# A change to a kernel

A Trainium2 kernel in Tile. Each change is traced through the code before it is run; then its result is given, and at the end why.

## The inputs

From the reference program:

~~~python
D_MODEL = 1024
BATCH = 1
SEQ = 256
DEPTH = 2
GRID_W = 64
N_GROUPS = 4
GROUP_W = D_MODEL // N_GROUPS
NA_HEADS = 4
NA_HEAD_DIM = GROUP_W // NA_HEADS
WIN_H = 8
WIN_W = 16
RWKV_HEADS = 4
RWKV_HEAD_DIM = GROUP_W // RWKV_HEADS
DECAY_LORA = 32
AAA_LORA = 32
GATE_LORA = 64
LN_X_EPS = 64e-5
POOL_GROUPS = 4
POOL_CH = GROUP_W // POOL_GROUPS
POOL_WINDOWS = (2, 4, 8, 16)
CONV_K = 3
FFN_DIM = 7 * D_MODEL // 2
N_EXPERTS = 8
TOP_K = 2
EXPERT_FFN = 7 * D_MODEL // 2
MOE_BLOCK = 256
N_DENSE = (DEPTH + 1) // 2
N_MOE = DEPTH // 2
RMS_EPS = 1e-6
RW_SHIFT_W = 3 * GROUP_W + DECAY_LORA + AAA_LORA
IN_W = 3 * GROUP_W + RW_SHIFT_W + GATE_LORA + GROUP_W + 3 * GROUP_W
kernel_name = 'hybrid_parallel_groups_encoder'
_drawn_inputs = setup_inputs
def setup_inputs(seed: int = 0) -> dict:
    key = jax.random.key(seed)
    keys = iter(jax.random.split(key, 32))
    def nrm(shape, std):
        return std * jax.random.normal(next(keys), shape, jnp.float32)
    def unif(shape, lo, hi):
        return jax.random.uniform(next(keys), shape, jnp.float32, lo, hi)
    G, L = GROUP_W, DEPTH
    return {
        'x': nrm((BATCH, SEQ, D_MODEL), 1.0),
        'c': nrm((BATCH, D_MODEL), 1.0),
        'ada_w': nrm((L, D_MODEL, 6 * D_MODEL), 0.5 * D_MODEL ** -0.5),
        'ada_b': nrm((L, 6 * D_MODEL), 0.02),
        'norm_g': 1.0 + nrm((L, 4, D_MODEL), 0.05),
        'w_in': nrm((L, D_MODEL, IN_W), D_MODEL ** -0.5),
        'w_out': nrm((L, N_GROUPS * G, D_MODEL), (N_GROUPS * G) ** -0.5),
        'na_rpb': nrm((L, NA_HEADS, 2 * WIN_H - 1, 2 * WIN_W - 1), 0.05),
        'rw_mu': unif((L, 2, RW_SHIFT_W), 0.0, 1.0),
        'rw_w0': unif((L, 2, G), -6.0, -1.0),
        'rw_w2': nrm((L, 2, DECAY_LORA, G), 0.5 * DECAY_LORA ** -0.5),
        'rw_a0': nrm((L, 2, G), 0.1),
        'rw_a2': nrm((L, 2, AAA_LORA, G), 0.5 * AAA_LORA ** -0.5),
        'rw_k_k': 0.85 + nrm((L, G), 0.05),
        'rw_k_a': 1.0 + nrm((L, G), 0.05),
        'rw_r_k': nrm((L, RWKV_HEADS, RWKV_HEAD_DIM), 0.1),
        'rw_lnx_w': 1.0 + nrm((L, G), 0.05),
        'rw_lnx_b': nrm((L, G), 0.02),
        'rw_g2': nrm((L, GATE_LORA, G), GATE_LORA ** -0.5),
        'pool_w': nrm((L, POOL_GROUPS, POOL_CH, POOL_CH), POOL_CH ** -0.5),
        'pool_scale': 1.0 + nrm((L, G), 0.1),
        'conv_w': nrm((L, CONV_K, G), CONV_K ** -0.5),
        'ffn_w1': nrm((N_DENSE, D_MODEL, FFN_DIM), D_MODEL ** -0.5),
        'ffn_w3': nrm((N_DENSE, D_MODEL, FFN_DIM), D_MODEL ** -0.5),
        'ffn_w2': nrm((N_DENSE, FFN_DIM, D_MODEL), FFN_DIM ** -0.5),
        'router_w': nrm((N_MOE, D_MODEL, N_EXPERTS), D_MODEL ** -0.5),
        'moe_w1': nrm((N_MOE, N_EXPERTS, D_MODEL, EXPERT_FFN), D_MODEL ** -0.5),
        'moe_w3': nrm((N_MOE, N_EXPERTS, D_MODEL, EXPERT_FFN), D_MODEL ** -0.5),
        'moe_w2': nrm((N_MOE, N_EXPERTS, EXPERT_FFN, D_MODEL), EXPERT_FFN ** -0.5),
    }
def setup_inputs(seed=0):
    import zlib
    import numpy as np
    out = dict(_drawn_inputs(seed))
    spreads = {}
    factors = {'na_rpb': 5.584, 'rw_w2': 4.566, 'rw_a0': 2.911, 'rw_lnx_w': 3.311, 'rw_lnx_b': 8.0}
    for name, (base, spread) in spreads.items():
        noise = np.random.default_rng([zlib.crc32(name.encode()), seed]).standard_normal(out[name].shape)
        drawn = base * np.exp(spread * noise) if base else spread * noise
        out[name] = __import__('jax').numpy.asarray(drawn.astype(out[name].dtype))
    for name, factor in factors.items():
        out[name] = (out[name] * factor).astype(out[name].dtype)
    return out
~~~

## The kernel

This version passes the check below. Parts that the changes do not touch are left out, as marked.

~~~python
from contextlib import ExitStack
import numpy as np
import concourse.bass as bass
import concourse.tile as tile
from concourse import mybir
from concourse._compat import with_exitstack
F32 = mybir.dt.float32
F32R = mybir.dt.float32r
U8 = mybir.dt.uint8
I32 = mybir.dt.int32
BF = mybir.dt.bfloat16
U32 = mybir.dt.uint32
AF = mybir.ActivationFunctionType
OP = mybir.AluOpType
AX = mybir.AxisListType
PSUM = bass.MemoryType.PSUM
T = 256
D = 1024
KB = D // 128
RMS_EPS = 1e-6
LN_X_EPS = 64e-5
DECAY = -0.6065306597126334
NE = 8
FFN_IT = 14
EXP_IT = 7
WINDOWS = (2, 4, 8, 16)
SH_M, SC_M, GT_M, SH_F, SC_F, GT_F = range(6)
_PC = [("mu", 14), ("w0", 4), ("a0", 4), ("kk", 2), ("ka", 2), ("rk", 2), ("lnw", 2), ("lnb", 2),
       ("ps", 2), ("cw", 6), ("ng", 32), ("ab", 48)]
PCO = {}
# ... lines 31 to 34 left out
NPC = _o
_CST = [("ident", 128), ("i2", 64), ("bones", 128), ("bones64", 128), ("m1s", 256), ("m1i", 128), ("m3", 256),
        ("iota", 128), ("it8", 8), ("tris", 128),
        ("ones", 128)]
CSO = {}
# ... lines 40 to 43 left out
NCST = _o
NLV = 5
NSLOT = 46
FRONT = (36, 52)
FILL = (0, 1, 1)
WV = (26, 5)
# ... lines 50 to 61 left out
    same = h[:, None] == h[None]
# ... lines 63 to 72 left out
        lo = np.clip(tt - w // 2, 0, T)
        hi = np.clip(tt - w // 2 + w, 0, T)
# ... lines 75 to 85 left out
        sb, tb = s[:, None] // b, t2[None] // b
# ... lines 87 to 93 left out
def kernel_body(ctx, tc, x, cc, cst, cst2, msk, ada, pcol, lora, poolw, rpb, win, winl, wout,
# ... lines 95 to 97 left out
    per = ctx.enter_context(tc.tile_pool(name="per", bufs=1))
    wp = ctx.enter_context(tc.tile_pool(name="wp", bufs=2))
    psum = ctx.enter_context(tc.tile_pool(name="psum", bufs=4, space=PSUM))
    def pa(name="pa"):
        return psum.tile([128, 512], F32, name=name, tag="A", bufs=4)
    def pb(name="pb"):
        return psum.tile([128, 512], F32, name=name, tag="B", bufs=4)
    cs = per.tile([128, NCST], F32, name="cs")
    mk = per.tile([128, (NLV + 1) * 256], U8, name="mk")
    xr = per.tile([128, 2, D], F32, name="xr")
    cB = per.tile([128, D], F32, name="cB")
    pcs = [per.tile([128, NPC], F32, name=f"pcs{l}") for l in range(2)]
    mods = [per.tile([128, 6, KB], F32, name=f"mods{l}") for l in range(2)]
    gcol = [per.tile([128, 4, KB], F32, name=f"gcol{l}") for l in range(2)]
    epsc = per.tile([128, 3], F32, name="epsc")
    gtB = per.tile([128, D], F32, name="gtB")
    rt = per.tile([128, KB * NE + 128], F32, name="rt")
    identr = per.tile([128, 128], F32R, name="identr")
    trisb = per.tile([128, 128], BF, name="trisb")
    onesb = per.tile([128, 128], BF, name="onesb")
    nc.sync.dma_start(cB, bass.AP(tensor=cc.tensor, offset=cc.offset, ap=[[0, 128], [1, D]]))
    pool.dma_start(xr, x)
    act.dma_start(cs, cst)
# ... lines 121 to 126 left out
    def C(n):
        o, w = CSO[n]
        return cs[:, o:o + w]
    ident = C("ident")
    act.activation(identr, ident, AF.Copy)
    act.activation(trisb, C("tris"), AF.Copy)
    act.activation(onesb, C("ones"), AF.Copy)
    def P(l, n, i=0, w=1):
        return pcs[l][:, PCO[n] + i:PCO[n] + i + w]
    act.activation(cB, cB, AF.Silu)
    def mm(o, a, b, start=True, stop=True):
        pe.matmul(o, a, b, start=start, stop=stop)
    def mm3(o, ah, al, bh, bl, start, stop):
        pe.matmul(o, ah, bh, start=start, stop=False)
        pe.matmul(o, ah, bl, start=False, stop=False)
        pe.matmul(o, al, bh, start=False, stop=stop)
    NR, NH = 3, 2
    xw = {"pool": None, "r": 0, "h": 0, "nr": 0, "nh": 0, "front": iter(())}
    def slot(kind, base, extra, tag, dt, name):
        xw[kind] += 1
        if xw["pool"] is not None and xw[kind] % (base + extra) >= base:
            return xw["pool"].tile([128, 2048], dt, name=name, tag="x" + tag, bufs=extra)
        return wp.tile([128, 2048], dt, name=name, tag=tag, bufs=base)
    def raw_chunk(src, w=2048):
        raw = next(xw["front"], None)
        if raw is None:
            raw = slot("r", NR, xw["nr"], "raw", F32, "raw")
        nc.sync.dma_start(raw[:, :w], src)
        return raw
    def chunk(src, w=2048):
        raw = raw_chunk(src, w)
        hi = slot("h", NH, xw["nh"], "hi", F32R, "whi")
        xw["h"] -= 1
        lo = slot("h", NH, xw["nh"], "lo", F32R, "wlo")
        act.activation(hi[:, :w], raw[:, :w], AF.Copy)
        dve.tensor_sub(lo[:, :w], raw[:, :w], hi[:, :w].bitcast(F32))
        return hi, lo
    def extra(st, nr, nh):
        xw.update(pool=st.enter_context(tc.tile_pool(name="xw", bufs=1, reuse_waits="tile")), r=0, h=0, nr=nr, nh=nh)
        st.callback(lambda: xw.update(pool=None))
    def split(hi, lo, src):
        act.activation(hi, src, AF.Copy)
        dve.tensor_sub(lo, src, hi.bitcast(F32))
    def bcast_col(dst, col, mk_=None):
        for hf in range(2):
            p = (mk_ or pb)("bc")
            for j in range(4):
                mm(p[:, j * 128:(j + 1) * 128],
                   col[:, 4 * hf + j:4 * hf + j + 1].to_broadcast([128, 128]), ident)
            act.activation(dst[:, hf * 512:(hf + 1) * 512], p, AF.Copy)
    def ada_chunk(l, v, ch):
        raw = raw_chunk(ada[l, v, ch])
        js = slice(2 * ch, 2 * ch + 2)
        for j in range(2):
            k = 2 * ch + j
            w = raw[:, j * D:(j + 1) * D]
            dve.tensor_tensor_reduce(w, w, cB, scale=1.0, scalar=P(l, "ab", v * KB + k), op0=OP.mult, op1=OP.add,
                                     accum_out=mods[l][:, v, k:k + 1])
        if v in (SC_M, SC_F):
            w = 0 if v == SC_M else 2
            dve.scalar_tensor_tensor(gcol[l][:, w, js], mods[l][:, v, js], 1.0, P(l, "ng", w * KB + 2 * ch, 2),
                                     op0=OP.add, op1=OP.mult)
        if v in (GT_M, GT_F):
            w = 1 if v == GT_M else 3
            dve.tensor_mul(gcol[l][:, w, js], mods[l][:, v, js], P(l, "ng", w * KB + 2 * ch, 2))
    def ada_vec(l, v):
        for ch in range(4):
            ada_chunk(l, v, ch)
    NOSYNC = mybir.DependencyInfo(mybir.DependencyClass.NoSync, mybir.DependencyReason.DATA)
    pin = {"last": None, "pl": None}
    def use_lnexp():
        pl = act.preload_act_table_set("natural_log_exp_and_others")
        if pin["last"] is not None:
            tc.add_manual_dep(pl.ins, pin["last"].ins.name, NOSYNC, reason="table set after its last user")
        pin["pl"] = pl
    def after_pl(i):
        if pin["pl"] is not None:
            tc.add_manual_dep(i.ins, pin["pl"].ins.name, NOSYNC, reason="table set before its first user")
            pin["pl"] = None
        return i
    def other_set(i):
        pin["last"] = i
    def rsqrt_of(dst, src, scale, eps):
        after_pl(act.activation(dst, src, AF.Ln, scale=scale, bias=eps))
        act.activation(dst, dst, AF.Exp, scale=-0.5)
    def rstd_of(parts):
        n = len(parts[0])
        ss = per.tile([128, 2, 2], F32, name="ss", tag="ss", bufs=2)
        rs = per.tile([128, 2], F32, name="rs", tag="rs", bufs=2)
        for tb in range(2):
            for i, ap in enumerate(parts[tb]):
                j = per.tile([128, D], BF, name="junk", tag="junk", bufs=1)
                act.activation(j[:, :ap.shape[-1]], ap, AF.Square, accum_out=ss[:, tb, i:i + 1])
        if n == 2:
            dve.tensor_add(rs, ss[:, :, 0], ss[:, :, 1])
            rsqrt_of(rs, rs, 1.0 / D, epsc[:, 0:1])
        else:
            rsqrt_of(rs, ss[:, :, 0], 1.0 / D, epsc[:, 0:1])
        return rs
    HALF = [slice(0, 512), slice(512, 1024)]
    def x_halves():
        return [[xr[:, tb, h] for h in HALF] for tb in range(2)]
    def h_transposed(l, w, v_sh, al):
        HH, HL = [], []
        rs = rstd_of(x_halves())
        dg = per.tile([128, 2, 128], F32, name="dg", tag="dg", bufs=1)
        for tb in range(2):
            dve.tensor_scalar(dg[:, tb, :], ident, rs[:, tb:tb + 1], None, op0=OP.mult)
        for k2 in range(KB // 2):
            p = pb("ht").rearrange("p (j t) -> p j t", j=2)
            for j in range(2):
                k = 2 * k2 + j
                for tb in range(2):
                    mm(p[:, j, tb * 128:(tb + 1) * 128], xr[:, tb, k * 128:(k + 1) * 128], dg[:, tb, :])
            hf = al("hf")
            for j in range(2):
                k = 2 * k2 + j
                act.activation(hf[:, j, :], p[:, j, :], AF.Identity, scale=gcol[l][:, w, k:k + 1],
                               bias=mods[l][:, v_sh, k:k + 1])
            hh, hl = al("hhi", F32R), al("hlo", F32R)
            dve.tensor_copy(hh, hf)
            dve.tensor_sub(hl, hf, hh.bitcast(F32))
            HH.append(hh)
            HL.append(hl)
        return HH, HL
    def v4(ap):
        return ap.rearrange("p (n f) -> p n f", n=4)
    def residual(ys, dst=None):
        rs = rstd_of(ys)
        for tb in range(2):
            for i, y in enumerate(ys[tb]):
                dve.tensor_mul(y, y, gtB[:, HALF[i]])
        for tb in range(2):
            for i, y in enumerate(ys[tb]):
                xh = xr[:, tb, HALF[i]]
                dve.scalar_tensor_tensor(xh, y, rs[:, tb:tb + 1], xh, op0=OP.mult, op1=OP.add)
                if dst is not None:
                    (nc.sync, act)[i].dma_start(dst[:, tb, HALF[i]], xh)
    def mixer(l, fillers):
        with ExitStack() as st:
            mp = st.enter_context(tc.tile_pool(name=f"mix{l}", bufs=1, reuse_waits="tile"))
            def slot_(name, dt=F32):
                return mp.tile([128, 512], dt, name=name, tag="s", bufs=NSLOT)
            def et(name, dt=F32):
                return slot_(name, dt).rearrange("p (e t) -> p e t", e=2)
            def n8(name):
                return slot_(name).rearrange("p (n f) -> p n f", n=8)
            def bd4(name):
                b = slot_(name).rearrange("p (n h t) -> p n h t", n=4, h=2)
                pool.memset(b[0:64, :, 1, :], 0.0)
                pool.memset(b[64:128, :, 0, :], 0.0)
                return b
            def flat(b, n):
                return b[:, n].rearrange("p h t -> p (h t)")
            HS = [slice(0, 64), slice(64, 128)]
            def put_bd(b, src):
                for h in range(2):
                    act.activation(b[HS[h], :, h, :], src[HS[h]], AF.Copy)
            lr = mp.tile([128, 5, T], F32, name="lr")
            pw = mp.tile([128, 2, 128], F32, name="pw")
            c2 = mp.tile([128, 2, 512], F32, name="c2")
            zr = mp.tile([128, 7, T + 2], F32, name="zr")
# ... lines 289 to 291 left out
            omu = mp.tile([128, 14], F32, name="omu")
            hw0 = mp.tile([128, 4], F32, name="hw0")
            ha0 = mp.tile([128, 4], F32, name="ha0")
            oka = mp.tile([128, 2], F32, name="oka")
# ... lines 296 to 302 left out
            def z_pair(ci, mk_, nb=2):
                if nb == 1:
                    hi, lo = chunk(winl[l], 1024)
                else:
                    hi, lo = chunk(win[l, ci])
                hi = hi.rearrange("p (b k f) -> p b k f", b=2, k=KB)
                lo = lo.rearrange("p (b k f) -> p b k f", b=2, k=KB)
# ... lines 310 to 315 left out
            def shifted(b, e):
                return zr[:, b, 0:T] if e == 0 else zr[:, b, 2:T + 2]
            def cur(b):
                return zr[:, b, 1:T + 1]
            p = z_pair(0, pb, nb=1)
            act.activation(zr[:, 6, 1:T + 1], p[:, 0, :], AF.Copy)
            lin = mp.tile([128, 2, T], F32, name="lin")
            for e in range(2):
                act.activation(lin[:, e, :], cur(6), AF.Identity, scale=omu[:, e * 7 + 6:e * 7 + 7])
                dve.scalar_tensor_tensor(lin[:, e, :], shifted(6, e), P(l, "mu", e * 7 + 6), lin[:, e, :],
                                         op0=OP.mult, op1=OP.add)
                act.activation(lin[0:32, e, :], lin[0:32, e, :], AF.Tanh)
            act.activation(lin[64:128, 0, :], lin[64:128, 0, :], AF.Tanh, scale=0.5)
            dve.tensor_scalar(lin[64:128, 0, :], lin[64:128, 0, :], 0.5, 0.5, op0=OP.mult, op1=OP.add)
            def z_rwkv(i):
                p = z_pair(i, pb)
                act.activation(zr[:, 2 * i:2 * i + 2, 1:T + 1], p, AF.Copy)
            st_r = {}
            def zmix(b, name):
                z = et(name)
                for e in range(2):
                    act.activation(z[:, e, :], cur(b), AF.Identity, scale=omu[:, e * 7 + b:e * 7 + b + 1])
                    dve.scalar_tensor_tensor(z[:, e, :], shifted(b, e), P(l, "mu", e * 7 + b), z[:, e, :],
                                             op0=OP.mult, op1=OP.add)
                return z
            lora_ = {}
            def rw_lora(hp):
                ch = slice(hp * 128, (hp + 1) * 128)
                pw_ = pb("lw").rearrange("p (e t) -> p e t", e=2)
                pa_ = pb("la").rearrange("p (e t) -> p e t", e=2)
                ld = et("ld")
                av = et("av")
                for e in range(2):
                    mm(pw_[:, e, :], lr[:, e, ch], lin[:, e, :])
                    mm(pa_[:, e, :], lr[:, 2 + e, ch], lin[:, e, :])
                    i = 2 * e + hp
                    act.activation(ld[:, e, :], pw_[:, e, :], AF.Tanh, scale=0.5, bias=hw0[:, i:i + 1])
                    other_set(act.activation(av[:, e, :], pa_[:, e, :], AF.Tanh, scale=0.5, bias=ha0[:, i:i + 1]))
                dve.tensor_scalar(ld, ld, 0.5 * DECAY, 0.5 * DECAY, op0=OP.mult, op1=OP.add)
                dve.tensor_scalar(av, av, 0.5, 0.5, op0=OP.mult, op1=OP.add)
                lora_[hp] = (ld, av)
            def rw_prep(hp):
                ld, av = lora_[hp]
                zk = zmix(2 + hp, "zdk")
                sq = et("sq")
                act.activation(sq, zk, AF.Square, scale=P(l, "kk", hp))
                pss = pb("ss")
                mm(pss, C("bones"), sq.rearrange("p e t -> p (e t)"))
# ... lines 364 to 388 left out
                def c4(ap):
                    return ap.rearrange("p e (c t) -> p e c t", c=4)
# ... lines 391 to 400 left out
                B = {n: [] for n in "ABKV"}
# ... lines 402 to 413 left out
            def b4(ap):
                return ap.to_broadcast([128, 4] + list(ap.shape[2:]))
            def rw_core(hp):
                R = st_r[hp]
# ... lines 418 to 480 left out
                for i in range(4):
                    for e in range(2):
# ... lines 483 to 487 left out
                        t_ = mp.tile([128, 128], F32, name="tU", tag="tU", bufs=2)
# ... lines 489 to 491 left out
                        if i < 3:
                            tc_ = c * 64 + (63 if e == 0 else 0)
                            dec = R["eP"][:, e, tc_:tc_ + 1]
                            if i:
                                sd = mp.tile([128, 128], F32, name="sd", tag="sd", bufs=2)
# ... lines 497 to 542 left out
            ya = {}
            def out_proj(ci, y, first, last):
                yh, yl = et("yhi", F32R), et("ylo", F32R)
                split(yh, yl, y)
# ... lines 547 to 560 left out
            Y = {}
            def attention():
# ... lines 563 to 589 left out
                for qb in range(2):
                    qs = slice(qb * 128, (qb + 1) * 128)
                    sm = mp.tile([128, 2, 4], F32, name="sm", tag="sm", bufs=2)
# ... lines 593 to 630 left out
            def wide(name):
                return mp.tile([128, 2, T + 32], F32, name=name, tag="wide", bufs=3)
            def pooling():
                PD = 16
# ... lines 635 to 687 left out
            def chain(*gs):
                for g in gs:
                    yield from g
            def weave(a, na, b, nb):
                ia = ib = 0
                for _ in a:
                    ia += 1
                    while ib * na < ia * nb:
                        if next(b, StopIteration) is StopIteration:
                            ib = 1 << 30
                        ib += 1
                for _ in b:
                    pass
            yrw = et("yrw")
            def fill(n):
                for _ in range(n):
                    if fillers:
                        fillers.pop(0)()
                yield
            def outs():
                yield from out_proj(0, Y["a"], True, False)
                yield from out_proj(1, Y["c"], False, False)
                yield from out_proj(2, Y["d"], False, False)
# ... lines 711 to 724 left out
    def ffn_layer(l, fillers):
        with ExitStack() as st:
            extra(st, 4, 2)
            fp = st.enter_context(tc.tile_pool(name="ffn", bufs=2, reuse_waits="tile"))
            hal = lambda n, dt=F32: fp.tile([128, 2, T], dt, name=n, tag=n, bufs=2 if dt is F32 else 4)
            hh, hl = h_transposed(l, 2, SH_F, hal)
            ya = [[pa(f"yf{tb}{hf}") for hf in range(2)] for tb in range(2)]
            nf = len(fillers)
            def up(it):
                g = []
                for w in range(2):
                    hi, lo = chunk(ffn[it, w])
                    hi = hi.rearrange("p (b k f) -> p b k f", b=2, k=KB)
                    lo = lo.rearrange("p (b k f) -> p b k f", b=2, k=KB)
                    p = pb(f"g{w}").rearrange("p (b t) -> p b t", b=2)
                    for b in range(2):
                        for k in range(KB):
                            mm3(p[:, b, :], hi[:, b, k, :], lo[:, b, k, :], hh[k // 2][:, k % 2, :],
                                hl[k // 2][:, k % 2, :], k == 0, k == KB - 1)
                    g.append(p)
                sg = fp.tile([128, 2, T], F32, name="sg")
                other_set(act.activation(sg, g[0], AF.Silu))
                dve.tensor_mul(sg, sg, g[1])
                ah = fp.tile([128, 2, T], F32R, name="ah")
                al = fp.tile([128, 2, T], F32R, name="al")
                split(ah, al, sg)
                return ah, al
            def down(it, ah, al):
                hi, lo = chunk(ffn[it, 2])
                hi = hi.rearrange("p (b f) -> p b f", b=2)
                lo = lo.rearrange("p (b f) -> p b f", b=2)
                for tb in range(2):
                    ts = slice(tb * 128, (tb + 1) * 128)
                    for hf in range(2):
                        for b in range(2):
                            mm3(ya[tb][hf], ah[:, b, ts], al[:, b, ts], hi[:, b, HALF[hf]], lo[:, b, HALF[hf]],
                                it == 0 and b == 0, it == FFN_IT - 1 and b == 1)
            prev = None
            done = 0
            for it in range(FFN_IT):
                a = up(it)
                if prev is not None:
                    down(it - 1, *prev)
                prev = a
                while done < nf and done * FFN_IT < (it + 1) * nf:
                    fillers[done]()
                    done += 1
            use_lnexp()
            bcast_col(gtB, gcol[l][:, 3, :])
            down(FFN_IT - 1, *prev)
            residual(ya)
    def moe_layer(l):
        with ExitStack() as st:
            extra(st, 2, 1)
            ep = st.enter_context(tc.tile_pool(name="moe", bufs=2, reuse_waits="tile"))
            one = st.enter_context(tc.tile_pool(name="moe1", bufs=1, reuse_waits="tile"))
            hTw = ep.tile([128, 4 * D], F32, name="hT", tag="xe", bufs=2)
            def front():
                n, half = 0, [hTw[:, 2 * D:]]
                while n < FRONT[1]:
# ... lines 785 to 787 left out
                    for tag in ("yac", "yhl"):
                        if n < FRONT[0]:
                            yield one.tile([128, 2 * D], F32, name="raw", tag=tag)
                            n += 1
                    if not half:
                        t = ep.tile([128, 4 * D], F32, name="raw", tag="xe", bufs=2)
# ... lines 794 to 800 left out
            hh = one.tile([128, 2, D], F32R, name="hh")
            hl = one.tile([128, 2, D], F32R, name="hl")
            rtg = one.tile([128, KB * NE + 128], F32, name="rtg")
            pool.memset(rtg[:, KB * NE:], 0.0)
            dve.tensor_mul(rtg[:, 0:KB * NE].rearrange("p (k e) -> p k e", e=NE),
                           rt[:, 0:KB * NE].rearrange("p (k e) -> p k e", e=NE),
                           gcol[l][:, 2, :, None].to_broadcast([128, KB, NE]))
            lb = one.tile([128, NE], F32, name="lb")
            p = pb("lb")[:, 0:128]
            for k in range(KB):
                mm(p, mods[l][:, SH_F, k:k + 1].to_broadcast([128, 128]), rt[:, k * NE:k * NE + 128],
                   k == 0, k == KB - 1)
            act.activation(lb, p[:, 0:NE], AF.Copy)
            m8 = one.tile([128, 2, 8], F32, name="m8")
            i8 = one.tile([128, 2, 8], U32, name="i8")
            lg = one.tile([128, 2, NE], F32, name="lg")
            pls = []
            for tb in range(2):
                pl = pa("pl")[:, 0:128]
                for k4 in range(2):
                    p = v4(pb("hT"))
                    for j in range(4):
                        k = 4 * k4 + j
                        pe.transpose(p[:, j], xr[:, tb, k * 128:(k + 1) * 128], ident)
                    if k4:
                        act.activation(hT[:, tb, 4:8, :], p, AF.Copy)
                    else:
                        dve.tensor_copy(hT[:, tb, 0:4, :], p)
                for k in range(KB):
# ... lines 830 to 837 left out
            sel1 = one.tile([128, 2, NE], F32, name="sel1")
            sel2 = one.tile([128, 2, NE], F32, name="sel2")
            selb = one.tile([128, 2, NE], BF, name="selb")
            gate = one.tile([128, 2, NE], F32, name="gate")
            gw = one.tile([128, 2, 4], F32, name="gw")
            posm = one.tile([128, 2, NE], F32, name="posm")
# ... lines 844 to 847 left out
            dve.tensor_add(selb, sel1, sel2)
            pp = pa("pos")
            mm(pp[:, 0:8], trisb, selb[:, 0, :])
            mm(pp[:, 8:16], trisb, selb[:, 1, :], True, False)
            mm(pp[:, 8:16], onesb, selb[:, 0, :], False, True)
            dve.scalar_tensor_tensor(posm, pp[:, 0:16].rearrange("p (b e) -> p b e", b=2), 1.0, selb,
                                     op0=OP.add, op1=OP.mult)
            acc = {}
            gsl = one.tile([128, NE + 3], F32, name="gsl")
            def natural():
                for tb in range(2):
                    act.activation(hh[:, tb, :], xr[:, tb, :], AF.Identity, scale=rs[:, tb:tb + 1])
                    dve.scalar_tensor_tensor(hl[:, tb, :], xr[:, tb, :], rs[:, tb:tb + 1], hh[:, tb, :].bitcast(F32),
                                             op0=OP.mult, op1=OP.subtract)
            def gates():
                dve.tensor_sub(gw[:, :, 0], m8[:, :, 1], m8[:, :, 0])
                act.activation(gw[:, :, 1], gw[:, :, 0], AF.Exp)
                dve.tensor_scalar(gw[:, :, 2], gw[:, :, 1], 1.0, None, op0=OP.add)
                dve.reciprocal(gw[:, :, 2], gw[:, :, 2])
                dve.tensor_mul(gw[:, :, 3], gw[:, :, 1], gw[:, :, 2])
                for tb in range(2):
                    dve.tensor_scalar(gate[:, tb, :], sel1[:, tb, :], gw[:, tb, 2:3], None, op0=OP.mult)
                    dve.scalar_tensor_tensor(gate[:, tb, :], sel2[:, tb, :], gw[:, tb, 3:4], gate[:, tb, :],
                                             op0=OP.mult, op1=OP.add)
            def gather(cols, w):
                xe = ep.tile([128, KB, 2, 256], F32R, name="xe", tag="xe", bufs=2)
                for k in range(KB):
                    ks = slice(k * 128, (k + 1) * 128)
                    p = pa("gx")[:, 0:w]
                    n = 0
                    for s in (hh, hl):
# ... lines 879 to 881 left out
                    xf = ep.tile([128, 256], F32, name="xf")
                    act.activation(xf[:, 0:w], p, AF.Identity, scale=gcol[l][:, 2, k:k + 1],
                                   bias=mods[l][:, SH_F, k:k + 1])
                    dve.tensor_copy(xe[:, k, 0, 0:w], xf[:, 0:w])
                    dve.tensor_sub(xe[:, k, 1, 0:w], xf[:, 0:w], xe[:, k, 0, 0:w].bitcast(F32))
                return xe
            def onehot(dst, ps):
                for tb in range(2):
                    dve.tensor_scalar(dst[:, tb, :], C("iota"), ps[:, tb:tb + 1], None, op0=OP.is_equal)
            def slot_gate(oh, g, i):
                p = pa("sg")
                for tb in range(2):
                    mm(p[:, 0:1], oh[:, tb, :].bitcast(F32), g[:, tb:tb + 1], tb == 0, tb == 1)
                dve.tensor_copy(gsl[:, i:i + 1], p[:, 0:1])
            def up(src, xe, eo, it, hook=None, bank=pb):
                so = slice(eo * 128, eo * 128 + 128)
                g = []
                for w in range(2):
                    if w and hook:
                        hook()
                    p = bank(f"e{w}")
                    for hf in range(2):
                        hi, lo = chunk(src(it, 2 * w + hf))
                        hi = hi.rearrange("p (k f) -> p k f", k=4)
                        lo = lo.rearrange("p (k f) -> p k f", k=4)
                        for j in range(4):
                            k = 4 * hf + j
                            mm3(p, xe[:, k, 0, so], xe[:, k, 1, so], hi[:, j, :], lo[:, j, :],
                                k == 0, k == KB - 1)
                    g.append(p)
                sg = ep.tile([128, 512], F32, name="sg")
                other_set(act.activation(sg, g[0], AF.Silu))
                dve.tensor_mul(sg, sg, g[1])
                return sg
            def mid(sg):
                p = pa("aT")
                for j in range(4):
                    pe.transpose(p[:, j * 128:(j + 1) * 128], sg[:, j * 128:(j + 1) * 128], ident)
                ah = ep.tile([128, 4, 128], F32R, name="ah")
                al = ep.tile([128, 4, 128], F32R, name="al")
                p = p.rearrange("p (j s) -> p j s", j=4)
                act.activation(ah, p, AF.Copy)
                dve.tensor_sub(al, p, ah.bitcast(F32))
                return ah, al
            def down(src, ye, ah, al, it):
                for hf in range(2):
                    hi, lo = chunk(src(it, 4 + hf))
                    hi = hi.rearrange("p (j f) -> p j f", j=2)
                    lo = lo.rearrange("p (j f) -> p j f", j=2)
                    for j in range(2):
                        jj = 2 * hf + j
                        for c in range(2):
                            cs_ = slice(c * 512, (c + 1) * 512)
                            mm3(ye[c], ah[:, jj, :], al[:, jj, :], hi[:, j, cs_], lo[:, j, cs_],
                                it == 0 and jj == 0, it == EXP_IT - 1 and jj == 3)
            def combine(ye, gi, oh, first, yf=None, last=True):
                po = pa("ohT")
                for tb in range(2):
                    pe.transpose(po[:, tb * 128:(tb + 1) * 128], oh[:, tb, :].bitcast(F32), ident)
                oT = ep.tile([128, 2, 128], F32R, name="oT", bufs=1)
                act.activation(oT, po[:, 0:256].rearrange("p (b s) -> p b s", b=2), AF.Copy)
                yhl = one.tile([128, 2, 2, 512], F32R, name="yhl", tag="yhl")
                yh, yl = yhl[:, 0], yhl[:, 1]
                if first:
                    acc["y"] = one.tile([128, 2, D], F32, name="yac", tag="yac")
                yac = acc["y"]
                for c in range(2):
                    act.activation(yh[:, c, :], ye[c], AF.Identity, scale=gsl[:, gi:gi + 1])
                    dve.scalar_tensor_tensor(yl[:, c, :], ye[c], gsl[:, gi:gi + 1], yh[:, c, :].bitcast(F32),
                                             op0=OP.mult, op1=OP.subtract)
                for tb in range(2):
                    for c in range(2):
                        p = pa("cb") if yf is None else yf[tb][c]
                        mm(p, oT[:, tb, :], yh[:, c, :], yf is None, False)
                        mm(p, oT[:, tb, :], yl[:, c, :], False, last)
                        sl = HALF[c]
                        if yf is not None:
                            continue
                        if first:
                            act.activation(yac[:, tb, sl], p, AF.Copy)
                        else:
                            dve.tensor_add(yac[:, tb, sl], yac[:, tb, sl], p)
            def fixed(e):
                return lambda it, i: moe[(e * EXP_IT + it) * 6 + i]
            ohs = {}
            xes = {}
            def prepare(pr):
                oh = ep.tile([128, 2, 2, 128], F32R, name="oh", tag="oh", bufs=2)
                for j in range(2):
                    e = 2 * pr + j
                    onehot(oh[:, :, j, :], posm[:, :, e])
                    ohs[e] = oh[:, :, j, :]
                if pr == 0:
                    natural()
                xe = gather(oh.rearrange("p b j s -> p b (j s)"), 256)
                xes[2 * pr], xes[2 * pr + 1] = (xe, 0), (xe, 1)
                if pr == 0:
                    gates()
                for e in (2 * pr, 2 * pr + 1):
                    slot_gate(ohs[e], gate[:, :, e], e)
            oc = one.tile([128, 8], F32, name="oc")
            oi = one.tile([128, 8], U32, name="oi")
            of = one.tile([128, 8], I32, name="of")
            ox = one.tile([128, 8], I32, name="ox")
            oif = one.tile([128, 8], F32, name="oif")
            cnt = one.tile([128, 8], F32, name="cnt")
            def count():
                p = pa("cnt")
                mm(p[:, 0:8], onesb, selb[:, 0, :], True, False)
                mm(p[:, 0:8], onesb, selb[:, 1, :], False, True)
                dve.tensor_copy(cnt, p[:, 0:8])
                dve.max(oc, cnt)
                dve.max_index(oi, oc, cnt)
                dve.tensor_scalar(of, oc, 128.0, None, op0=OP.is_gt)
                dve.tensor_copy(oif, oi)
                dve.tensor_scalar(ox, oif, float(EXP_IT * 6), None, op0=OP.mult)
            prepare(0)
            count()
            pend = None
            fin = None
            for e in range(NE):
                for it in range(EXP_IT):
                    aa = []
                    sg = up(fixed(e), *xes[e], it, (lambda: aa.extend(mid(pend[2]))) if pend else None)
                    if pend is not None:
                        pe_, pit, psg = pend
                        if pit == 0:
                            ye = [pa("ye0"), pa("ye1")]
                        down(fixed(pe_), ye, *aa, pit)
                        if pit == EXP_IT - 1:
                            combine(ye, pe_, ohs[pe_], pe_ == 0)
                            if pe_ == NE - 2:
                                fin = ep.tile([128, 2, 2, D], F32R, name="fin", tag="xe", bufs=2)
                                for tb in range(2):
                                    split(fin[:, 0, tb, :], fin[:, 1, tb, :], acc["y"][:, tb, :])
                    pend = (e, it, sg)
                    if it == 4 and e % 2 == 1 and e + 1 < NE:
                        prepare((e + 1) // 2)
            pe_, pit, psg = pend
            ah, al = mid(psg)
            bcast_col(gtB, gcol[l][:, 3, :])
            yf = [[pb(f"yf{tb}{c}") for c in range(2)] for tb in range(2)]
            for tb in range(2):
                for c in range(2):
                    mm(yf[tb][c], identr, fin[:, 0, tb, HALF[c]], True, False)
                    mm(yf[tb][c], identr, fin[:, 1, tb, HALF[c]], False, False)
            down(fixed(pe_), ye, ah, al, pit)
            combine(ye, pe_, ohs[pe_], False, yf)
            def over(i):
                ov = nc.values_load(of[0:1, i:i + 1], min_val=0, max_val=1)
                with tc.If(ov > 0):
                    base = nc.sync.value_load(ox[0:1, i:i + 1], min_val=0, max_val=(NE - 1) * EXP_IT * 6)
                    def src(it, j):
                        return moe[bass.ds(base + (it * 6 + j), 1)].rearrange("o p f -> p (o f)")
                    es = one.tile([128, NE], F32, name="es", tag="es")
                    dve.tensor_scalar(es, it8, oif[:, i:i + 1], None, op0=OP.is_equal)
                    pe2 = one.tile([128, 2, 2], F32, name="pe2", tag="pe2")
                    tmp = one.tile([128, NE], F32, name="etmp", tag="etmp")
                    for tb in range(2):
                        for q, a in ((0, posm), (1, gate)):
                            dve.scalar_tensor_tensor(tmp, a[:, tb, :], 1.0, es, op0=OP.mult, op1=OP.mult,
                                                     accum_out=pe2[:, q, tb:tb + 1])
                    dve.tensor_scalar(pe2[:, 0, :], pe2[:, 0, :], -128.0, None, op0=OP.add)
                    oh = ep.tile([128, 2, 128], F32R, name="oho", tag="oh", bufs=2)
                    onehot(oh, pe2[:, 0, :])
                    slot_gate(oh, pe2[:, 1, :], NE + i)
                    xe = gather(oh, 128)
                    yo = [pa("yo0"), pa("yo1")]
                    for it in range(EXP_IT):
                        a = mid(up(src, xe, 0, it, bank=pa))
                        down(src, yo, *a, it)
                    combine(yo, NE + i, oh, False, yf)
                    if i < 2:
                        over(i + 1)
            over(0)
            use_lnexp()
            residual(yf, out)
    mraw = raw_chunk(msk, (NLV + 1) * 256)
    act.activation(mk, mraw[:, :(NLV + 1) * 256], AF.Copy)
    use_lnexp()
    for ch in range(4):
        ada_chunk(0, SC_M, ch)
        ada_chunk(0, SH_M, ch)
    mixer(0, [lambda v=v: ada_vec(0, v) for v in (GT_M, SC_F, SH_F)])
    if stop == 1:
        nc.sync.dma_start(out, xr)
        return
    ffn_layer(0, [lambda v=v: v() for v in
                  [lambda: ada_vec(0, GT_F)] +
                  [lambda v=v: ada_vec(1, v) for v in (SC_M, SH_M, GT_M)]])
    if stop == 2:
        nc.sync.dma_start(out, xr)
        return
    mixer(1, [lambda v=v: ada_vec(1, v) for v in (SC_F, SH_F, GT_F)])
    if stop == 3:
        nc.sync.dma_start(out, xr)
        return
    moe_layer(1)
def _pack(inp):
    g = {k: np.asarray(v) for k, v in inp.items()}
    L = 2
# ... lines 1083 to 1088 left out
    def colw(a, n):
        return a.reshape(a.shape[:-1] + (n, 128))
    pc = np.zeros((L, 128, NPC), f)
    def put(l, n, a):
        a = np.moveaxis(a, -1, 0).reshape(128, -1)
        pc[l, :, PCO[n]:PCO[n] + a.shape[1]] = a
# ... lines 1095 to 1110 left out
    lo = np.zeros((L, 128, 5, 256), f)
# ... lines 1112 to 1117 left out
    for q in range(4):
        s = slice((q % 2) * 64, (q % 2) * 64 + 64)
        pw[:, s, q // 2, s] = g["pool_w"][:, q]
    o["poolw"] = pw
# ... lines 1122 to 1137 left out
    for i, pr in enumerate(pairs):
        if pr is None:
            wi[:, i] = w[:, :, 512:768].reshape(L, KB, 128, 256).transpose(0, 2, 1, 3).reshape(L, 128, 2048)
        else:
            wi[:, i] = np.stack([blk(pr[0]), blk(pr[1])], axis=2).reshape(L, 128, 2048)
    o["win"] = wi
# ... lines 1144 to 1161 left out
_INS = ["x", "cc", "cst", "cst2", "msk", "ada", "pcol", "lora", "poolw", "rpb", "win", "winl", "wout", "ffn",
        "router", "moe"]
def kernel(**inputs):
# ... lines 1165 to 1167 left out
    packed = _pack(inputs)
    nc = _bacc.Bacc("TRN2", target_bir_lowering=False, num_devices=1)
    arrays, args = {}, []
    for name in _INS:
        a = packed[name]
        arrays[f"in_{name}_dram"] = a
        args.append(nc.dram_tensor(f"in_{name}_dram", a.shape, mybir.dt.from_np(a.dtype),
                                   kind="ExternalInput").ap())
    args.append(nc.dram_tensor("out_0_dram", (128, 2, D), F32, kind="ExternalOutput").ap())
# ... lines 1177 to 1182 left out
~~~

## The check

Each version is built for the chip and then run in the instruction-level simulator with its race detector on. The run must end, and the outputs must be finite and agree with the reference within bounds. A version can fail by a data race, a semaphore race, a deadlock, NaN or inf, wrong values, a read of memory that it has not written, or a refusal by the build. The simulator fills memory that was never written with NaN and refuses most reads of bytes that still belong to an earlier tile. Tile gives a tile its slot at its first write; tiles of one tag take their slots in the order in which the code first writes them, while other ready work may be reordered; a deadlock over slots is found when the kernel is built. The race detector takes semaphore waits and drains, with what follows from them, as order. Queue order serves between TensorE's matmuls and transposes, except in the row-tile case below; on another engine it does not order a compute instruction's write after an earlier compute instruction's read, whatever the distance. It also counts as data races, when nothing orders them, two engines on one PSUM bank and 32-partition quadrant, reads included; two matmuls from different row tiles of one tiling mode into one bank and quadrant; and two Pool instructions in which different Q7 cores both read or both write the same 16 partitions, the cores being counted from each operand's start partition. A wait on an engine's compute instruction covers its earlier compute instructions. Most reads of SBUF or PSUM bytes last written under another tensor's name are refused, padding included.

## Change 1, to the kernel above

~~~diff
--- before.py
+++ after.py
@@ -147,19 +147,23 @@
         if xw["pool"] is not None and xw[kind] % (base + extra) >= base:
             return xw["pool"].tile([128, 2048], dt, name=name, tag="x" + tag, bufs=extra)
         return wp.tile([128, 2048], dt, name=name, tag=tag, bufs=base)
-    def raw_chunk(src, w=2048):
+    def raw_chunk(src, w=2048, parts=1):
         raw = next(xw["front"], None)
         if raw is None:
             raw = slot("r", NR, xw["nr"], "raw", F32, "raw")
-        nc.sync.dma_start(raw[:, :w], src)
+        for q in range(parts):
+            c = slice(q * w // parts, (q + 1) * w // parts)
+            nc.sync.dma_start(raw[:, c], src[:, c])
         return raw
-    def chunk(src, w=2048):
-        raw = raw_chunk(src, w)
+    def chunk(src, w=2048, parts=1):
+        raw = raw_chunk(src, w, parts)
         hi = slot("h", NH, xw["nh"], "hi", F32R, "whi")
         xw["h"] -= 1
         lo = slot("h", NH, xw["nh"], "lo", F32R, "wlo")
-        act.activation(hi[:, :w], raw[:, :w], AF.Copy)
-        dve.tensor_sub(lo[:, :w], raw[:, :w], hi[:, :w].bitcast(F32))
+        for q in range(parts):
+            c = slice(q * w // parts, (q + 1) * w // parts)
+            act.activation(hi[:, c], raw[:, c], AF.Copy)
+            dve.tensor_sub(lo[:, c], raw[:, c], hi[:, c].bitcast(F32))
         return hi, lo
     def extra(st, nr, nh):
         xw.update(pool=st.enter_context(tc.tile_pool(name="xw", bufs=1, reuse_waits="tile")), r=0, h=0, nr=nr, nh=nh)
@@ -923,9 +927,9 @@
                 act.activation(ah, p, AF.Copy)
                 dve.tensor_sub(al, p, ah.bitcast(F32))
                 return ah, al
-            def down(src, ye, ah, al, it):
+            def down(src, ye, ah, al, it, parts=1):
                 for hf in range(2):
-                    hi, lo = chunk(src(it, 4 + hf))
+                    hi, lo = chunk(src(it, 4 + hf), parts=parts)
                     hi = hi.rearrange("p (j f) -> p j f", j=2)
                     lo = lo.rearrange("p (j f) -> p j f", j=2)
                     for j in range(2):
@@ -934,33 +938,35 @@
                             cs_ = slice(c * 512, (c + 1) * 512)
                             mm3(ye[c], ah[:, jj, :], al[:, jj, :], hi[:, j, cs_], lo[:, j, cs_],
                                 it == 0 and jj == 0, it == EXP_IT - 1 and jj == 3)
-            def combine(ye, gi, oh, first, yf=None, last=True):
+            def combine(ye, gi, oh, oT=None, yhl=None):
                 po = pa("ohT")
                 for tb in range(2):
                     pe.transpose(po[:, tb * 128:(tb + 1) * 128], oh[:, tb, :].bitcast(F32), ident)
-                oT = ep.tile([128, 2, 128], F32R, name="oT", bufs=1)
+                if oT is None:
+                    oT = ep.tile([128, 2, 128], F32R, name="oT")
+                    yhl = one.tile([128, 2, 2, 512], F32R, name="yhl", tag="yhl")
                 act.activation(oT, po[:, 0:256].rearrange("p (b s) -> p b s", b=2), AF.Copy)
-                yhl = one.tile([128, 2, 2, 512], F32R, name="yhl", tag="yhl")
-                yh, yl = yhl[:, 0], yhl[:, 1]
+                for c in range(2):
+                    act.activation(yhl[:, 0, c, :], ye[c], AF.Identity, scale=gsl[:, gi:gi + 1])
+                    dve.scalar_tensor_tensor(yhl[:, 1, c, :], ye[c], gsl[:, gi:gi + 1],
+                                             yhl[:, 0, c, :].bitcast(F32), op0=OP.mult, op1=OP.subtract)
+                return oT, yhl
+            def back(p, oT, yhl, tb, c, parts=(0, 1), start=True, stop=True):
+                for m in parts:
+                    mm(p, oT[:, tb, :], yhl[:, m, c, :], start and m == 0, stop and m == 1)
+            def add_up(first, cy):
                 if first:
                     acc["y"] = one.tile([128, 2, D], F32, name="yac", tag="yac")
-                yac = acc["y"]
-                for c in range(2):
-                    act.activation(yh[:, c, :], ye[c], AF.Identity, scale=gsl[:, gi:gi + 1])
-                    dve.scalar_tensor_tensor(yl[:, c, :], ye[c], gsl[:, gi:gi + 1], yh[:, c, :].bitcast(F32),
-                                             op0=OP.mult, op1=OP.subtract)
                 for tb in range(2):
                     for c in range(2):
-                        p = pa("cb") if yf is None else yf[tb][c]
-                        mm(p, oT[:, tb, :], yh[:, c, :], yf is None, False)
-                        mm(p, oT[:, tb, :], yl[:, c, :], False, last)
-                        sl = HALF[c]
-                        if yf is not None:
-                            continue
+                        p = pa("cb")
+                        back(p, *cy, tb, c)
+                        y = acc["y"][:, tb, HALF[c]]
                         if first:
-                            act.activation(yac[:, tb, sl], p, AF.Copy)
+                            act.activation(y, p, AF.Copy)
                         else:
-                            dve.tensor_add(yac[:, tb, sl], yac[:, tb, sl], p)
+                            dve.tensor_add(y, y, p)
+            BLK = [(tb, c) for tb in range(2) for c in range(2)]
             def fixed(e):
                 return lambda it, i: moe[(e * EXP_IT + it) * 6 + i]
             ohs = {}
@@ -1009,24 +1015,26 @@
                             ye = [pa("ye0"), pa("ye1")]
                         down(fixed(pe_), ye, *aa, pit)
                         if pit == EXP_IT - 1:
-                            combine(ye, pe_, ohs[pe_], pe_ == 0)
+                            add_up(pe_ == 0, combine(ye, pe_, ohs[pe_]))
                             if pe_ == NE - 2:
                                 fin = ep.tile([128, 2, 2, D], F32R, name="fin", tag="xe", bufs=2)
                                 for tb in range(2):
                                     split(fin[:, 0, tb, :], fin[:, 1, tb, :], acc["y"][:, tb, :])
                     pend = (e, it, sg)
+                    if it == 3 and e == NE - 1:
+                        bcast_col(gtB, gcol[l][:, 3, :])
                     if it == 4 and e % 2 == 1 and e + 1 < NE:
                         prepare((e + 1) // 2)
             pe_, pit, psg = pend
             ah, al = mid(psg)
-            bcast_col(gtB, gcol[l][:, 3, :])
-            yf = [[pb(f"yf{tb}{c}") for c in range(2)] for tb in range(2)]
-            for tb in range(2):
-                for c in range(2):
-                    mm(yf[tb][c], identr, fin[:, 0, tb, HALF[c]], True, False)
-                    mm(yf[tb][c], identr, fin[:, 1, tb, HALF[c]], False, False)
-            down(fixed(pe_), ye, ah, al, pit)
-            combine(ye, pe_, ohs[pe_], False, yf)
+            yf = {bc: pb("yf") for bc in BLK}
+            for tb, c in BLK:
+                for m in range(2):
+                    mm(yf[tb, c], identr, fin[:, m, tb, HALF[c]], m == 0, False)
+            down(fixed(pe_), ye, ah, al, pit, 2)
+            cy = combine(ye, pe_, ohs[pe_])
+            for tb, c in BLK:
+                back(yf[tb, c], *cy, tb, c, (0,), False, False)
             def over(i):
                 ov = nc.values_load(of[0:1, i:i + 1], min_val=0, max_val=1)
                 with tc.If(ov > 0):
@@ -1050,12 +1058,18 @@
                     for it in range(EXP_IT):
                         a = mid(up(src, xe, 0, it, bank=pa))
                         down(src, yo, *a, it)
-                    combine(yo, NE + i, oh, False, yf)
+                    co = combine(yo, NE + i, oh, oTo, yhlo)
+                    for tb, c in BLK:
+                        back(yf[tb, c], *co, tb, c, (0, 1), False, False)
                     if i < 2:
                         over(i + 1)
+            oTo = ep.tile([128, 2, 128], F32R, name="oT")
+            yhlo = one.tile([128, 2, 2, 512], F32R, name="yhl", tag="yac")
             over(0)
+            for tb, c in BLK:
+                back(yf[tb, c], *cy, tb, c, (1,), False)
             use_lnexp()
-            residual(yf, out)
+            residual([[yf[tb, c] for c in range(2)] for tb in range(2)], out)
     mraw = raw_chunk(msk, (NLV + 1) * 256)
     act.activation(mk, mraw[:, :(NLV + 1) * 256], AF.Copy)
     use_lnexp()
~~~

### Trace

**Step 1. Hunks in diff order.**
- `raw_chunk`/`chunk` gain `parts`: the DMA, ACT copy and DVE subtract run on column slices `c`. Tags raw, hi, lo (and x forms) are unchanged.
- MoE `down` gains `parts` and passes it to `chunk`.
- `combine` is split into `combine` (po, `oT`, `yhl`), `back` (matmuls) and `add_up` (`cb` banks, `yac`). Tag `oT` goes from `bufs=1` to the pool's 2.
- Loop: `add_up(..., combine(...))`; `bcast_col(gtB, ...)` moves to e=7, it=3 (tag B).
- Tail: `yf` becomes a dict of four tag-B tiles; the last `down` uses 2 parts; the hi half of expert 7 is added before `over(0)`.
- `over` uses tiles `oTo` (tag oT) and `yhlo` (tag yac), made outside the `If`; the lo half of expert 7 follows `over(0)`, then `residual`.

**Step 2. Slices with `parts=1`.** q=0 gives `c = 0:w`, so `src[:, 0:w]` must be a legal full slice. For `moe[(e*7+it)*6+i]`, the rearrange `"o p f -> p (o f)"` in `over` fixes the row as [partitions, f]; win rows are `reshape(L, 128, 2048)`. The destination `raw[:, :w]` was already two-dimensional, w being 1024 for `winl` and 6·256 = 1536 for `msk`. The packing of ada and others is left out. The printed shapes match. In `over` the dynamic AP is sliced over its full extent, which moves no address.

**Step 3. Slices with `parts=2`.** Only the last `down(fixed(pe_), ye, ah, al, pit, 2)` uses them. q=0 covers 0:1024 and q=1 covers 1024:2048, with no gap or overlap. Each ACT slice reads only its own DMA's bytes, each DVE slice its own `hi`. With `hi` viewed as j=2, f=1024, j=0 uses the first slice and j=1 the second. The Trainium skill's DMA page says that two DMAs are ordered only by a completion semaphore; here they write disjoint columns, and Tile waits on each for its reader. Every byte is written before it is read.

**Step 4. Expert loop, e=0.** The call at e=1, it=0 evaluates `combine(ye, 0, ohs[0])` first: `po` (A), `oT`, `yhl[:,0,c]` by ACT, `yhl[:,1,c]` by DVE. Then `add_up(True, ...)` makes `yac` and, for four (tb,c), a `cb` bank. `back` with defaults gives m=0: start True, stop False; m=1: start False, stop True. A two-matmul sum of hi and lo, as before. First trip copies into `acc["y"]`; experts 1 to 6 add onto it. At e=6 `fin` is split from `acc["y"]`. Order over tag A (po, then four cb) is as before, ye being released once `yhl` is filled. ACT and DVE both read `ye[c]`; the DVE line also reads `yhl[:,0,c]`, which ACT writes, so DVE comes after ACT on that bank.

**Step 5. Front buffers.** Could a front `raw` on tag yac or yhl collide? They are handed out only while `n < FRONT[0]` = 36. The first `combine` falls after expert 0's 42 chunks. The remaining front lines are left out, but the call order on those tags has not moved.

**Step 6. Moved `bcast_col`.** At e=7, it=3, tag B sees e0, e1, bc, bc, then e0, e1 of it=4. Each bc tile is freed by its ACT copy; e0 and e1 are freed by Silu and the multiplies. With four slots nothing in this sequence waits on a later instruction. `gcol[1][:,3]` was filled by the mixer's `GT_F` filler. `gtB` is next read in the final `residual`; its older readers belong to `mixer(1)`. No use of `gtB` lies between.

**Step 7. Does `yf` get four B banks?** It needs all four. The last B tiles, e0 and e1 of it=6, are read into `psg` before; bc is long free. After this nothing takes tag B: `over` calls `up(..., bank=pa)`. Tag A in `over` holds yo0, yo1, e0, e1 at most, then aT after e0/e1 are consumed. Expert 7's ye0/ye1 are freed by `cy = combine(...)`, ahead of the `If`.

**Step 8. Accumulation flags in `yf`.** Per bank: identr·fin hi, start True; identr·fin lo, start False; hi half of expert 7 with `parts=(0,)`, start False, stop False; up to three overflow pairs, all False; at last `(1,)` with start False and default `stop`, so `stop and m == 1` is True. Exactly one start per bank, four banks apart. The Trainium skill's PSUM page says matmuls without the first flag add where the bit is set, and that two open groups conflict only in a shared bank and quadrant. The sum is complete: fin + hi + overflow + lo.

**Step 9. Does anything overwrite `cy` before its late read?** `cy[0]` is the eighth oT tile, live until after `over(0)`. With two slots `oTo` takes the slot of expert 6's oT, whose `cb` matmuls are done. One slot would have made `oTo` wait on a read placed after the `If`; the removed `bufs=1` prevents that. `cy[1]` holds the sole yhl slot, and `combine(yo, NE + i, oh, oTo, yhlo)` skips the `oT is None` branch, so no tile is asked of yhl. `yhlo` is in tag yac: 2·2·512·4 = 8192 bytes, equal to yac. Its predecessor's last reader is the `fin` split; expert 7 makes no `add_up`. No circular wait.

**Step 10. Tiles first written inside the `If`.** Are `oTo`/`yhlo` read where unwritten? Reads are only in `back(yf, *co, ...)`, after `combine` writes all of `oTo` (256 columns) and all four [512] blocks of `yhlo` in the same body. Levels i=1, 2 rewrite them after earlier matmuls; ACT and DVE writes get Tile's waits on PE. If the branch is skipped, nobody reads them. Both names are assigned before `over(0)` runs.

**Step 11. Late lo half if the branch is skipped.** The final `back(..., (1,), False)` reads `yhl[:,1]`, written by DVE ahead of the `If`. The dependency is on tracked tiles and its instruction sits outside the conditional, so Tile owes the wait there. `residual` reads `yf` after the last stop; its nested list is [tb][c].

**Step 12. Space, in bytes per partition.**
- per: 30528 from printed tiles.
- wp: 24576 + 2·16384 = 57344.
- xw (2 raw, 1 hi, 1 lo): 32768.
- ep: xe 32768, xf 2048, sg 4096, ah 4096, al 4096, oh 4096, oT 2048 = 53248.
- one: four 8192 tiles plus about 1664 = 34432.

The total is 208320 against 208·1024 = 212992, the skill's approximate usable size. About 4.6 KB remains after the 1024-byte growth, less any hidden small tile.

**Step 13. Weighing.** No fault was met. The riskiest new access is the read of `cy` after `over(0)`; separate slots for `oTo` and `yhlo` (`tag="yac"`) close it. Residual doubts are tile lifetimes spanning nested `If`s and the narrow space margin. The forecast is that it should pass.

Verdict before the run: it passes the check (chance of passing: 86 in 100).

### Result

The version passed the check.

## Why change 1 passed

A near version deadlocked:

~~~text
DeadlockException: Deadlock detected!
Tile oT_14965 (needed by I-14007, BassTileConditionalBlock from kernel.py::1039) is waiting for a slot of tag 'oT' (without tag= or offset=, a tile's tag is its name) of pool 'moe' (bufs=2); only 1 of that tag's slots is held (by oT_13982), but this control-flow block can't start until as many are free as its body uses.
If the tiles on a line above must be live at the same time, raise bufs= for their tag or give some of them another tag.
  line 1188, in kernel: with _tile.TileContext(nc) as tc:
~~~

From that version to this one:

~~~diff
--- before.py
+++ after.py
@@ -939,11 +939,12 @@
                             mm3(ye[c], ah[:, jj, :], al[:, jj, :], hi[:, j, cs_], lo[:, j, cs_],
                                 it == 0 and jj == 0, it == EXP_IT - 1 and jj == 3)
-            def combine(ye, gi, oh, tag="yhl"):
+            def combine(ye, gi, oh, oT=None, yhl=None):
                 po = pa("ohT")
                 for tb in range(2):
                     pe.transpose(po[:, tb * 128:(tb + 1) * 128], oh[:, tb, :].bitcast(F32), ident)
-                oT = ep.tile([128, 2, 128], F32R, name="oT")
+                if oT is None:
+                    oT = ep.tile([128, 2, 128], F32R, name="oT")
+                    yhl = one.tile([128, 2, 2, 512], F32R, name="yhl", tag="yhl")
                 act.activation(oT, po[:, 0:256].rearrange("p (b s) -> p b s", b=2), AF.Copy)
-                yhl = one.tile([128, 2, 2, 512], F32R, name="yhl", tag=tag)
                 for c in range(2):
                     act.activation(yhl[:, 0, c, :], ye[c], AF.Identity, scale=gsl[:, gi:gi + 1])
@@ -1058,9 +1059,11 @@
                         a = mid(up(src, xe, 0, it, bank=pa))
                         down(src, yo, *a, it)
-                    co = combine(yo, NE + i, oh, "yac")
+                    co = combine(yo, NE + i, oh, oTo, yhlo)
                     for tb, c in BLK:
                         back(yf[tb, c], *co, tb, c, (0, 1), False, False)
                     if i < 2:
                         over(i + 1)
+            oTo = ep.tile([128, 2, 128], F32R, name="oT")
+            yhlo = one.tile([128, 2, 2, 512], F32R, name="yhl", tag="yac")
             over(0)
             for tb, c in BLK:
~~~

The place most likely to break is the late read of expert 7's operands. `back(yf[tb, c], *cy, tb, c, (1,), False)` stands after `over(0)`, so `cy`'s `oT` and `yhl` stay held across the whole conditional.

In the near version `combine` itself made an `oT` on every call, so each nested `over` level asked for its own tile inside the `If`. The message gives the rule: the control-flow block "can't start until as many are free as its body uses". Tag `oT` of pool `moe` has `bufs=2` and one slot was held, by `oT_13982`, which by the code is `cy`'s tile, the only `oT` read after the block. One slot was therefore free, while the three nested levels i = 0, 1, 2 create three `oT` tiles. The held slot is released only by the read after the block, and the block waits for slots.

The passing version creates one `oTo` and one `yhlo` before `over(0)` and passes them in: `combine(yo, NE + i, oh, oTo, yhlo)`. The branch `if oT is None` is then skipped, and the body needs only the one `oT` slot that `oTo` takes at its first write, inside the block. Two slots hold `cy`'s tile and `oTo`. `yhlo` takes tag `yac`, whose `acc["y"]` was last read by the `fin` split, so the single `yhl` slot can stay with `cy`.

The rule comes from the message.

On a chip. No chip run of this version is shown, and a pass in the simulator leaves that open.

The trace in hindsight. Steps 9 and 10 decided it: `cy` is held across the block, `oTo` has the second slot, and the body makes no further `oT`. Step 9 does not state the rule that a conditional block needs its body's slots free before it starts, but the line it quotes, which skips the `oT is None` branch, is the one that closes that risk.

Two details are wrong, without effect on the verdict. Step 10 says that `oTo` and `yhlo` are read only in `back`, but the DVE line in `combine` also reads `yhlo`'s hi half, just after ACT writes it. Step 12's 30528 bytes for `per` recounts to 30464 from the printed tiles padded to 32 bytes. Recounted: `yhlo` is 2·2·512·4 = 8192 bytes, the same as `yac`; expert 0 takes 7·6 = 42 chunks; expert 7's `oT` is the eighth.

Step 5 rests partly on the left-out lines of `front`, and step 2 on left-out packing. The pass settles the doubts of step 13, lifetimes across the nested `If`s and the space margin, for the build and simulator only.

To carry over. When a tile that the body does not use is kept live across a Tile conditional block, count the slots of its tag that the whole body, nested blocks included, requests, and check that as many are free while the outer tile is held.
